# A change to a kernel

A Trainium2 kernel in Tile for eight cores. Each change is traced through the code before it is run; then its result is given, and at the end why.

## The inputs

From the reference program:

~~~python
D_MODEL = 1024
BATCH = 1
SEQ = 2048
DEPTH = 2
GRID_W = 64
CTX_LEN = 256
N_MIXERS = 2
N_RWKV = (DEPTH + N_MIXERS - 1) // N_MIXERS
N_MLA = DEPTH // N_MIXERS
NORM_EPS = 1e-6
RWKV_HEAD = 64
RWKV_HEADS = D_MODEL // RWKV_HEAD
DECAY_LORA = 64
ICLR_LORA = 64
GN_EPS = 64e-5
N_DIR = 2
MLA_HEADS = 16
QK_NOPE = 64
QK_ROPE = 32
V_HEAD = 64
Q_LORA = 384
KV_LORA = 256
MLA_GATE = MLA_HEADS * V_HEAD
MLA_IN = Q_LORA + KV_LORA + QK_ROPE + MLA_GATE
ROPE_THETA = 10000.0
Q_BLOCK = 128
kernel_name = 'hybrid_rwkv7_mla_dit_prefix'
_drawn_inputs = setup_float32
def setup_float32(seed: int = 0) -> dict:
    key = jax.random.key(0)
    ks = iter(jax.random.split(key, 40))
    nrm = lambda shape, scale: scale * jax.random.normal(next(ks), shape, jnp.float32)
    D, NR, NM = D_MODEL, N_RWKV, N_MLA
    return {
        'x': nrm((BATCH, SEQ, D), 1.0),
        'c': nrm((BATCH, D), 1.0),
        'ctx': nrm((BATCH, CTX_LEN, D), 1.0),
        'c_ctx': nrm((D,), 1.0),
        'norm_g': 1.0 + nrm((DEPTH, D), 0.05),
        'mod_w': nrm((DEPTH, D, 3 * D), 0.5 * D ** -0.5),
        'mod_b': nrm((DEPTH, 3 * D), 0.05),
        'rwkv_mu': jax.random.uniform(next(ks), (NR, 6, D), jnp.float32),
        'rwkv_w_in': nrm((NR, 4, D, D), D ** -0.5),
        'rwkv_w0': jax.random.uniform(next(ks), (NR, N_DIR, D), jnp.float32, -6.0, -1.0),
        'rwkv_w1': nrm((NR, N_DIR, D, DECAY_LORA), D ** -0.5),
        'rwkv_w2': nrm((NR, N_DIR, DECAY_LORA, D), 0.5 * DECAY_LORA ** -0.5),
        'rwkv_a0': nrm((NR, N_DIR, D), 0.1),
        'rwkv_a1': nrm((NR, N_DIR, D, ICLR_LORA), D ** -0.5),
        'rwkv_a2': nrm((NR, N_DIR, ICLR_LORA, D), 0.5 * ICLR_LORA ** -0.5),
        'rwkv_k_k': 0.85 + nrm((NR, D), 0.05),
        'rwkv_k_a': 1.0 + nrm((NR, D), 0.05),
        'rwkv_r_k': nrm((NR, RWKV_HEADS, RWKV_HEAD), 0.1),
        'rwkv_lnx_g': 1.0 + nrm((NR, D), 0.05),
        'rwkv_lnx_b': nrm((NR, D), 0.02),
        'rwkv_w_out': nrm((NR, D, D), D ** -0.5),
        'mla_w_in': nrm((NM, D, MLA_IN), D ** -0.5),
        'mla_q_norm_g': 1.0 + nrm((NM, Q_LORA), 0.05),
        'mla_w_qb': nrm((NM, Q_LORA, MLA_HEADS * (QK_NOPE + QK_ROPE)), Q_LORA ** -0.5),
        'mla_kv_norm_g': 1.0 + nrm((NM, KV_LORA), 0.05),
        'mla_w_kvb': nrm((NM, KV_LORA, MLA_HEADS * (QK_NOPE + V_HEAD)), KV_LORA ** -0.5),
        'mla_w_out': nrm((NM, MLA_GATE, D), MLA_GATE ** -0.5),
        'final_g': 1.0 + nrm((D,), 0.05),
    }
def setup_float32(seed=0):
    import zlib
    import numpy as np
    out = dict(_drawn_inputs(seed))
    spreads = {}
    factors = {'ctx': 3.32,
     'c_ctx': 4.531,
     'norm_g': 3.912,
     'rwkv_w1': 8.0,
     'rwkv_w2': 8.0,
     'rwkv_a0': 8.0,
     'rwkv_k_k': 3.102,
     'rwkv_k_a': 3.37,
     'rwkv_lnx_g': 8.0,
     'rwkv_lnx_b': 8.0,
     'mla_q_norm_g': 8.0,
     'mla_w_qb': 4.229,
     'mla_kv_norm_g': 8.0}
    for name, (base, spread) in spreads.items():
        noise = np.random.default_rng([zlib.crc32(name.encode()), seed]).standard_normal(out[name].shape)
        drawn = base * np.exp(spread * noise) if base else spread * noise
        out[name] = __import__('jax').numpy.asarray(drawn.astype(out[name].dtype))
    for name, factor in factors.items():
        out[name] = (out[name] * factor).astype(out[name].dtype)
    return out
def setup_inputs():
    return {k: jnp.asarray(v).astype(jnp.bfloat16) for k, v in setup_float32(0).items()}
~~~

## The kernel

This version passes the check below. Parts that the changes do not touch are left out, as marked.

~~~python
import math
from contextlib import ExitStack
import numpy as np
import concourse.bass as bass
from concourse import mybir
from concourse.kernels.custom_comms.mesh import (
    tile_mesh_allgather_device,
    tile_mesh_alltoall_device,
)
F32 = mybir.dt.float32
F32R = mybir.dt.float32r
F16 = mybir.dt.float16
BF16 = mybir.dt.bfloat16
ACTF = mybir.ActivationFunctionType
ALU = mybir.AluOpType
AX = mybir.AxisListType
RG = [list(range(8))]
# ... lines 18 to 39 left out
def _const_f16():
# ... lines 41 to 73 left out
    hi = (np.arange(128) % 64 >= 32).astype(np.float64)
# ... lines 75 to 92 left out
def kernel(tc, ins, outs):
    nc = tc.nc
    V, A, P, PE, SP = nc.vector, nc.scalar, nc.gpsimd, nc.tensor, nc.sync
    es = ExitStack()
    with es:
        _emit(tc, nc, V, A, P, PE, SP, ins, outs, es)
def _emit(tc, nc, V, A, P, PE, SP, ins, outs, es):
# ... lines 100 to 113 left out
    pid = SP.partition_id()
# ... lines 115 to 122 left out
        A.dma_start(out=vecs[row : row + n, :], in_=ap)
# ... lines 124 to 138 left out
    P.dma_start(out=cst[:], in_=cst_d[:, :])
    def C(k):
# ... lines 141 to 143 left out
    SP.dma_start(out=hm[:], in_=hm_d[bass.ds(pid, 1), :].partition_broadcast(128))
# ... lines 145 to 150 left out
    blkm = cpool.tile([128, 128], F32R, name="blkm")
    V.tensor_scalar_mul(blkm[:], C("blk"), 1.0 / 64)
    idf32 = cpool.tile([128, 128], F32, name="idf32")
    V.tensor_copy(idf32[:], C("id"))
    epsn = cpool.tile([128, 1], F32, name="epsn")
    V.memset(epsn[:], 1e-6)
    epsg = cpool.tile([128, 1], F32, name="epsg")
    V.memset(epsg[:], 64e-5)
    idb = cpool.tile([128, 128], BF16, name="idb")
    V.tensor_copy(idb[:], C("id"))
    keep = es.enter_context(tc.sbuf_pool(name="keep", bufs=1))
    xT = keep.tile([128, 8, 292], BF16, name="xT")
    gs = keep.tile([128, 8, 288], F16, name="gs")
    vT = keep.tile([128, 128], F32, name="vT")
    modT = keep.tile([128, 2, 2, 24], F32, name="modT")
    A0 = keep.tile([128, 2, 2, 8], F32, name="A0")
    def VC(key, i=0):
        c = rows[key] + i
        return vT[:, c : c + 1]
    w_qb = keep.tile([128, 3, 192], BF16, name="w_qb")
    w_kvb = keep.tile([128, 2, 256], BF16, name="w_kvb")
    w2 = keep.tile([128, 128], BF16, name="w2")
    a2 = keep.tile([128, 128], BF16, name="a2")
    st = ExitStack()
    tok = st.enter_context(tc.sbuf_pool(name="tok", bufs=1, side="right"))
    xr = tok.tile([128, 3, 1024], BF16, name="xr")
    x2d = ins["x"][0, :, :]
    c2d = ins["ctx"][0, :, :]
    V.memset(xr[:, 2, :], 0.0)
    SP.dma_start(out=xr[1:128, 0, :], in_=x2d[bass.ds(pid * 256, 127), :])
    SP.dma_start(out=xr[:, 1, :], in_=x2d[bass.ds(pid * 256 + 127, 128), :])
    SP.dma_start(out=xr[0:1, 2, :], in_=x2d[bass.ds(pid * 256 + 255, 1), :])
    SP.dma_start(out=xr[0:1, 0, :], in_=x2d[bass.ds((pid * 256 + 2047) % 2048, 1), :])
    SP.dma_start(out=xr[1:2, 2, :], in_=x2d[bass.ds((pid * 256 + 256) % 2048, 1), :])
    SP.dma_start(out=xr[2:3, 2, :], in_=c2d[bass.ds((pid * 32 + 255) % 256, 1), :])
    SP.dma_start(out=xr[3:35, 2, :], in_=c2d[bass.ds(pid * 32, 32), :])
    SP.dma_start(out=xr[35:36, 2, :], in_=c2d[bass.ds((pid * 32 + 32) % 256, 1), :])
    modw = tok.tile([128, 2, 8, 384], BF16, name="modw")
    for l in range(2):
        A.dma_start(out=modw[:, l, :, :], in_=ins["mod_w"][l, :, :].rearrange("(k p) c -> p k c", p=128))
    w1 = tok.tile([128, 8, 2, 64], BF16, name="w1")
    a1 = tok.tile([128, 8, 2, 64], BF16, name="a1")
    for d in range(2):
        A.dma_start(out=w1[:, :, d, :], in_=ins["rwkv_w1"][0, d, :, :].rearrange("(k p) r -> p k r", p=128))
        A.dma_start(out=a1[:, :, d, :], in_=ins["rwkv_a1"][0, d, :, :].rearrange("(k p) r -> p k r", p=128))
    w_in = {}
    for j in (1, 0, 2, 3):
        w_in[j] = tok.tile([128, 8, 1024], BF16, name="w_in", bufs=3)
        SP.dma_start(out=w_in[j][:], in_=ins["rwkv_w_in"][0, j, :, :].rearrange("(k p) c -> p k c", p=128))
    SP.dma_start(out=w2[:], in_=ins["rwkv_w2"][0, :, :, :].rearrange("d r c -> (d r) c"))
    SP.dma_start(out=a2[:], in_=ins["rwkv_a2"][0, :, :, :].rearrange("d r c -> (d r) c"))
    SP.dma_start(out=w_qb[:], in_=ins["mla_w_qb"][0, :, :].rearrange("(k p) c -> p k c", p=128))
# ... lines 203 to 209 stand in the diff
    hida = rkp.tile([128, 8, 2, 288], F16, name="hida")
    with tc.psum_pool(name="ps0", bufs=2) as ps0, tc.sbuf_pool(name="sc0", bufs=2, side="right") as sc0, tc.sbuf_pool(
        name="one0", bufs=1, side="right"
    ) as one0:
        pv = ps0.tile([128, 128], BF16, name="pv", bufs=1)
        PE.transpose(pv[:], vecs[:], idb[:])
# ... lines 216 to 218 left out
        A.activation(cs[:], csr, ACTF.Tanh, scale=0.5)
        V.scalar_tensor_tensor(cs[:], cs[:], 1.0, csr, ALU.add, ALU.mult)
# ... lines 221 to 223 left out
        for l in range(2):
            for b in range(3):
# ... lines 226 to 231 left out
                A.activation(mine[:, l, b, :], pm[:], ACTF.Identity, bias=VC("mod_b", l * 3 + b))
        allm = one0.tile([128, 8, 12], F32, name="allm")
        tile_mesh_allgather_device(
            tc, allm[:], mine[:].rearrange("p l b s -> p (l b s)"), "R p f -> S p R f", replica_groups=RG
        )
        amv = allm[:].rearrange("p r (l b s) -> p l s r b", l=2, b=3)
        for l in range(2):
            for s in range(2):
                V.tensor_copy(modT[:, l, s, :].rearrange("p (r b) -> p r b", b=3), amv[:, l, s])
        for l in range(2):
            g0 = rows["norm_g"] + l * 8
            for s in range(2):
                V.scalar_tensor_tensor(
                    A0[:, l, s, :], modT[:, l, s, 8:16], 1.0, vT[:, g0 : g0 + 8], ALU.add, ALU.mult
                )
        for k in range(8):
            px = ps0.tile([128, 292], BF16, name="px")
            for t, (n, o) in enumerate(((128, 0), (128, 128), (36, 256))):
                PE.transpose(px[:, o : o + n], xr[0:n, t, k * 128 : (k + 1) * 128], idb[0:n, 0:n])
            if k % 2:
                V.tensor_copy(xT[:, k, :], px[:])
            else:
                A.copy(xT[:, k, :], px[:])
        sq = one0.tile([128, 8, 292], F32R, name="sq")
        for k in range(8):
            A.activation(sq[:, k, :], xT[:, k, :], ACTF.Square)
# ... lines 258 to 263 left out
        for k in range(8):
            for s, (lo, hi) in enumerate(((0, 258), (258, 292))):
                V.scalar_tensor_tensor(
                    h[:, k, lo:hi], xT[:, k, lo:hi], A0[:, 0, s, k : k + 1], rstd[:, lo:hi], ALU.mult, ALU.mult
                )
                A.activation(h[:, k, lo:hi], h[:, k, lo:hi], ACTF.Identity, bias=modT[:, 0, s, k : k + 1])
# ... lines 270 to 274 left out
        for co, ho, n in ((0, 1, 256), (256, 259, 32)):
            P.tensor_copy(hc[:, :, co : co + n], h[:, :, ho : ho + n])
            V.tensor_add(xx[:, :, co : co + n], h[:, :, ho - 1 : ho - 1 + n], h[:, :, ho + 1 : ho + 1 + n])
        V.scalar_tensor_tensor(xx[:], xx[:], 0.5, hc[:], ALU.mult, ALU.subtract)
        hid = one0.tile([128, 2, 288], F16, name="hid")
        send = one0.tile([128, 8, 3, 288], F16, name="send")
        def lerp(j):
            lj = sc0.tile([128, 8, 288], F16, name="lerp")
            for k in range(8):
                V.scalar_tensor_tensor(lj[:, k, :], xx[:, k, :], VC("mu", j * 8 + k), hc[:, k, :], ALU.mult, ALU.add)
            return lj
        for i, (j, wt) in enumerate(((4, w1), (5, a1))):
            lj = lerp(j)
            pp = ps0.tile([128, 288], F32, name="pp", bufs=3)
            for k in range(8):
                PE.matmul(pp[:], lhsT=wt[:, k].rearrange("p d r -> p (d r)"), rhs=lj[:, k, :], start=(k == 0), stop=(k == 7))
            if i == 0:
                A.activation(hid[:, 0, :], pp[:], ACTF.Tanh)
            else:
                A.copy(hid[:, 1, :], pp[:])
        tile_mesh_allgather_device(tc, hida[:], hid[:], "R p j f -> S p R j f", replica_groups=RG)
        for j in (1, 0, 2, 3):
            lj = lerp(j)
            for m in range(8):
                pp = ps0.tile([128, 288], F32, name="pp", bufs=3)
                for k in range(8):
                    PE.matmul(
                        pp[:], lhsT=w_in[j][:, k, m * 128 : (m + 1) * 128], rhs=lj[:, k, :],
                        start=(k == 0), stop=(k == 7),
                    )
                if j < 3:
                    if m % 2:
                        A.copy(send[:, m, j, :], pp[:])
                    else:
                        V.tensor_copy(send[:, m, j, :], pp[:])
                else:
                    th = sc0.tile([128, 288], F32, name="th")
                    A.activation(th[:], pp[:], ACTF.Tanh, scale=0.5)
                    V.scalar_tensor_tensor(gs[:, m, :], th[:], 1.0, pp[:], ALU.add, ALU.mult)
# ... lines 314 to 336 stand in the diff
    idh = C("id")
    cx = hs.tile([128, 3, 256], F16, name="cx")
    for j in range(3):
        P.tensor_copy(cx[:, j, :].rearrange("p (r t) -> p r t", r=8), rkv[:, :, j, 256:288])
    hx = hs.tile([128, 2, 256], F16, name="hx")
    for j in range(2):
        P.tensor_copy(hx[:, j, :].rearrange("p (r t) -> p r t", r=8), hida[:, :, j, 256:288])
    def gv(j, g):
        return cx[:, j, :] if g == 0 else rkv[:, g - 1, j, 0:256]
# ... lines 346 to 352 left out
    ka = VC("rwkv_k_a")
    for hh in range(2):
        V.memset(cs[H[hh], hh, :], -0.5)
        V.tensor_scalar_mul(cs[H[hh], 1 - hh, 0:1], ka[H[hh]], 0.5)
        V.tensor_scalar(cs[H[hh], 1 - hh, 1:2], ka[H[hh]], -0.5, 1.0, ALU.mult, ALU.add)
    ka2 = hs.tile([128, 1], F32, name="ka2")
    V.tensor_scalar(ka2[:], ka, -1.0, 2.0, ALU.mult, ALU.add)
    kah = hs.tile([128, 1], F32, name="kah")
    V.tensor_scalar_mul(kah[:], ka, 0.5)
    rowm = hs.tile([128, 2], F32, name="rowm")
    V.tensor_copy(rowm[:], C("rowm"))
    blkrk = hs.tile([128, 128], F16, name="blkrk")
    V.tensor_scalar_mul(blkrk[:], C("blk"), VC("rwkv_r_k"))
    kk = hs.tile([128, 9, 256], F16, name="kk")
    base = hs.tile([128, 9, 2, 256], F16, name="base")
    ta = hs.tile([128, 9, 2, 256], F16, name="ta")
    PC = hs.tile([128, 2, 36], F32, name="PC")
    ys = hs.tile([128, 9, 256], F32R, name="ys")
    with tc.psum_pool(name="psA", bufs=3) as psA, tc.sbuf_pool(name="scA", bufs=3) as scA:
        for g in range(9):
            k = gv(1, g)
            sq = scA.tile([128, 256], F32R, name="ksq")
            A.activation(sq[:], k, ACTF.Square, scale=VC("rwkv_k_k"))
# ... lines 376 to 379 left out
            A.activation(nr[:], nr[:], ACTF.Abs_reciprocal_sqrt)
            V.scalar_tensor_tensor(kk[:, g, :], k, VC("rwkv_k_k"), nr[:], ALU.mult, ALU.mult)
            for hh in range(2):
                P.tensor_copy(base[H[hh], g, 1 - hh, :], k[H[hh]])
                V.tensor_copy(base[H[hh], g, hh, :], kk[H[hh], g, :])
    with ExitStack() as e2:
        mps = e2.enter_context(tc.psum_pool(name="mps", bufs=4))
        wps = e2.enter_context(tc.psum_pool(name="wps", bufs=1))
        lvp = e2.enter_context(tc.psum_pool(name="lvp", bufs=1))
# ... lines 389 to 395 stand in the diff
                for b in range(NW):
                    t = w1p.tile([128, 4, 64], F16, name="W1_%d_%d_%d" % (d, lv, b))
                    P.memset(t[:], 0.0)
                    W1[d, lv, b] = t
        seen = [0, 0]
        state = {}
        def mp(shape, dt=F32):
            return mps.tile(shape, dt, name="mp")
        def sp(shape, dt=F32):
            return mps.tile(shape, dt, name="mp")
        def prep0(d, g):
            u = state[d, g] = {}
            r = gv(0, g)
            pw = mp([128, 2, 256])
            PE.matmul(pw[:, 0, :], lhsT=w2[H[d], :], rhs=hv(0, g)[H[d]], start=True, stop=True)
            PE.matmul(pw[:, 1, :], lhsT=a2[H[d], :], rhs=hv(1, g)[H[d]], start=True, stop=True)
            sg = wk.tile([128, 256], F32, name="sg", bufs=2)
            A.activation(sg[:], pw[:, 0, :], ACTF.Tanh, scale=0.5, bias=par[:, d : d + 1])
            V.tensor_scalar(sg[:], sg[:], 0.5, 0.5, ALU.mult, ALU.add)
            A.activation(ta[:, g, d, :], pw[:, 1, :], ACTF.Tanh, scale=0.5, bias=par[:, 2 + d : 3 + d])
            yield
            cum = wk.tile([128, 256], F32, name="cum", bufs=2)
            if d == 0:
                V.tensor_tensor_scan(cum[:], C("scan"), sg[:], 0.0, ALU.mult, ALU.add)
            else:
                V.tensor_tensor_scan(cum[:, ::-1], C("scan"), sg[:, ::-1], 0.0, ALU.mult, ALU.add)
            E1 = wk.tile([128, 4, 65], F32, name="E1", bufs=2)
            if d == 0:
                P.memset(E1[:, :, 0:1], 1.0)
                inc, exc, pcc = E1[:, :, 1:65], E1[:, :, 0:64], 64
            else:
                P.memset(E1[:, :, 64:65], 1.0)
                inc, exc, pcc = E1[:, :, 0:64], E1[:, :, 1:65], 0
            A.activation(inc, c4(cum[:]), ACTF.Exp, scale=-THETA)
            E3 = wk.tile([128, 4, 64], F32, name="E3", bufs=2)
            A.activation(E3[:], c4(cum[:]), ACTF.Exp, scale=THETA)
            PCg = PC[:, d, 4 * g : 4 * g + 4]
            yield
            coef = wk.tile([128, 2, 256], F16, name="coef", bufs=2)
            for s_ in range(2):
                V.tensor_scalar(coef[:, s_, :], ta[:, g, d, :], cs[:, s_, 0:1], cs[:, s_, 1:2], ALU.mult, ALU.add)
            AR = u["AR"] = wk.tile([128, 4, 2, 64], F32R, name="AR", bufs=6)
            V.tensor_mul(AR[:, :, 0, :], c4(kk[:, g, :]), exc)
            P.tensor_mul(AR[:, :, 1, :], c4(r), inc)
            BK = wk.tile([128, 4, 2, 64], F16, name="BK", bufs=2)
            V.tensor_mul(
                BK[:].rearrange("p c s t -> p s c t"),
                base[:, g].rearrange("p s (c t) -> p s c t", c=4),
# ... lines 444 to 466 stand in the diff
            AR, KB = u["AR"], u["KB"]
            wm = C("wm%d" % d).unsqueeze(1).to_broadcast([128, 4, 128])
            Wp = [mp([128, 4, 128]) for hh in range(2)]
            for c in range(4):
                for hh in range(2):
                    PE.matmul(
                        Wp[hh][:, c, :],
                        lhsT=KB[H[hh], c].rearrange("p a t -> p (a t)"),
                        rhs=AR[H[hh], c].rearrange("p a t -> p (a t)"),
                        start=True, stop=True,
                    )
            return [lambda hh=hh: V.tensor_mul(u["W"][hh][:], Wp[hh][:], wm) for hh in range(2)]
# ... lines 479 to 484 stand in the diff
                h = H[hh]
                PE.matmul(
                    ti[h].rearrange("p q c t -> p (q c) t"), lhsT=idh[h, h], rhs=i8[h], start=True, stop=False,
                    skip_group_check=True,
                )
# ... lines 490 to 501 left out
            b0 = C("b0_%d" % d).rearrange("p (q t) -> p q t", q=2).unsqueeze(2).to_broadcast([128, 2, 4, 64])
            return [lambda: V.tensor_mul(u["TT"][:], ti[:], b0)]
        def p_tv(pair):
            tpv = mp([128, 2, 4, 64], F16)
            for i, (d, g) in enumerate(pair):
                v4 = c4(gv(2, g))
                for c in range(4):
                    for hh in range(2):
                        PE.transpose(tpv[H[1 - hh], i, c, :], v4[H[hh], c, :], idh[H[hh], H[hh]])
            return [
                lambda i=i, u=u, hh=hh: A.copy(state[u]["VG"][H[1 - hh], :, hh, :], tpv[H[1 - hh], i])
                for i, u in enumerate(pair)
                for hh in range(2)
# ... lines 515 to 520 stand in the diff
                        PE.transpose(tpa[H[hh], i, c, :], state[u]["at"][H[hh], c, :], idh[H[hh], H[hh]])
# ... lines 522 to 527 stand in the diff
                        tpb[:, i, c, :], state[u]["KBp"][H[hh], c].rearrange("p s t -> p (s t)"), idh[H[hh], H[hh]]
                    )
            return [lambda i=i, u=u: A.copy(state[u]["KBT"][:, hh], tpb[:, i]) for i, u in enumerate(pair)]
        def p_ak(pair):
            pk = mp([128, 2, 4, 64])
            for i, u_ in enumerate(pair):
                u = state[u_]
                for c in range(4):
                    for hh in range(2):
                        PE.matmul(
                            pk[H[hh], i, c, :], lhsT=u["W"][hh][H[1 - hh], c, 0:64], rhs=u["VG"][H[1 - hh], c, hh, :],
                            start=True, stop=True,
                        )
            return [lambda i=i, u=u: A.copy(state[u]["X"][:, :, 64:128], pk[:, i]) for i, u in enumerate(pair)]
        class Lv:
            pass
        def lv_up(d, g, lv):
            u = state[d, g]
            TT, W = u["TT"], u["W"]
# ... lines 547 to 554 left out
            for c in range(4):
                for hh in range(2):
                    PE.matmul(
                        up[H[hh], c, :], lhsT=W[hh][H[hh], c, 0:64], rhs=tcol(TT[H[hh], 0, c, :], oT, n, nb),
# ... lines 559 to 561 left out
            L.w1 = W1[d, lv, seen[d] % NW]
# ... lines 563 to 565 left out
        def lv_w1(d, g, lv, L):
            up, n, nb, oT, w1 = L.up, L.n, L.nb, L.oT, L.w1
            w1v = tall(w1[:], oT, n, nb)
            if lv == 4:
                A.activation(w1v, up, ACTF.Copy, scale=rowm[:, d : d + 1])
            else:
                lm = C("lv%d_%d" % (d, lv))
# ... lines 573 to 581 left out
        def lv_id(d, g, lv, L):
            if lv in ACC:
                TT = state[d, g]["TT"]
                for q, off in ((0, L.oT), (1, L.oTT)):
                    for hh in range(2):
                        h = H[hh]
                        PE.matmul(
                            L.dl[h, q].rearrange("p c (b t) -> p (c b) t", b=L.nb), lhsT=idh[h, h],
                            rhs=tall(TT[h, q], off, L.n, L.nb), start=(q == 0), stop=False, skip_group_check=True,
                        )
        def lv_dl(d, g, lv, L):
            TT = state[d, g]["TT"]
            acc = lv in ACC
            n, nb, w1 = L.n, L.nb, L.w1
            for c in range(4):
                for hh in range(2):
                    PE.matmul(
                        L.dl[H[hh], 0, c, :], lhsT=TT[H[hh], 1, c, :], rhs=tcol(w1[H[hh], c, :], L.oT, n, nb),
                        start=not acc, stop=True, skip_group_check=True,
                    )
                for hh in range(2):
                    PE.matmul(
                        L.dl[H[hh], 1, c, :], lhsT=w1[H[hh], c, :], rhs=tcol(TT[H[hh], 1, c, :], L.oTT, n, nb),
                        start=not acc, stop=True, skip_group_check=True,
                    )
            t0 = TT[:]
# ... lines 608 to 617 left out
        visited = set()
        done = []
        def t_pq(d, g):
            u = state[d, g]
            TT, X, vg = u["TT"], u["X"], u["VG"]
            pq = sp([128, 4, 128])
# ... lines 624 to 630 stand in the diff
        def t_pm(d, g):
            u = state[d, g]
            Q, kbt, W = u["Q"], u["KBT"], u["W"]
            pm = sp([128, 2, 4, 64])
            for c in range(4):
                for hh in range(2):
                    PE.matmul(pm[H[hh], 0, c, :], lhsT=Q[H[hh], c, :], rhs=kbt[H[hh], hh, c, :], start=True, stop=True)
                for hh in range(2):
# ... lines 639 to 646 stand in the diff
            ]
        def s_upd(d, g, c):
            with tc.high_priority(offset=400):
                s_upd0(d, g, c)
        def s_upd0(d, g, c):
            u = state[d, g]
            s_new = u["S"][:, c, :]
            if prev[d] is None:
                V.memset(s_new, 0.0)
            else:
                s_old, pc, pt = prev[d]
# ... lines 658 to 664 stand in the diff
            for d, g in pair:
                u = state[d, g]
                u["np"] = npt
                for c in range(4):
                    for hh in range(2):
                        PE.matmul(
                            npt[H[hh], d, c, :], lhsT=u["KBT"][:, hh, c, :], rhs=u["VG"][:, c, hh, :],
# ... lines 672 to 675 left out
        def t_ch(pair, i):
            for d, g in pair:
                u = state[d, g]
                c = i if d == 0 else 3 - i
                npt = u["np"]
                for hh in range(2):
                    PE.matmul(
                        npt[H[hh], d, c, :], lhsT=u["MM"][H[hh], c, :], rhs=u["S"][H[hh], c, :],
                        start=False, stop=True, skip_group_check=True,
                    )
                prev[d] = (u["S"][:, c, :], PC[:, d, 4 * g + c : 4 * g + c + 1], npt[:, d, c, :])
            if i < 3:
                return [lambda d=d, g=g: s_upd(d, g, i + 1 if d == 0 else 2 - i) for d, g in pair]
            return []
        def t_py(d, g):
            u = state[d, g]
# ... lines 692 to 700 left out
            for c in range(4):
                for hh in range(2):
                    PE.matmul(
                        py[H[hh], c, :], lhsT=u["S"][H[hh], c, :], rhs=u["RQ"][H[hh], c, :],
                        start=False, stop=True, skip_group_check=True,
                    )
            pyf = py[:].rearrange("p c t -> p (c t)")
            if g in visited:
                done.append(g)
# ... lines 710 to 715 stand in the diff
            a, b = prep0(*pair[0]), prep0(*pair[1])
            more = True
            while more:
                more = False
                for x in (a, b):
                    if next(x, 0) is None:
                        more = True
                yield
        def p0_all(i):
            for _ in p0_gen(pairs[i]):
                pass
        def slots(i):
            sl = [[] for _ in range(10)]
            if i > 0:
                t = pairs[i - 1]
                sl[0] += [lambda: t_pq(*t[0])]
                sl[1] += [lambda: t_pq(*t[1])]
                sl[2] += [lambda: t_pm(*t[0])]
                sl[3] += [lambda: t_pm(*t[1]), lambda: t_N(t)]
                for c in range(4):
                    sl[4 + c] += [lambda c=c: t_ch(t, c)]
                sl[8] += [lambda: t_py(*t[0])]
                sl[9] += [lambda: t_py(*t[1])]
            if i + 1 < 9:
                n = pairs[i + 1]
                sl[0] += [lambda: p_W(*n[0])]
                sl[1] += [lambda: p_W(*n[1])]
                sl[2] += [lambda: p_tv(n)]
                sl[3] += [lambda: p_ti(*n[0])]
                sl[4] += [lambda: p_ti(*n[1])]
                sl[5] += [lambda: p_ta(n)]
                sl[6] += [lambda: p_tb(n, 0)]
                sl[7] += [lambda: p_tb(n, 1)]
                sl[8] += [lambda: p_ak(n)]
            if i + 2 < 9:
                a, b = [prep0(*u) for u in pairs[i + 2]]
# ... lines 752 to 757 stand in the diff
        wpt = wps.tile([128, 512], F32, name="wpt")
        def keep_warm(n):
            PE.matmul(wpt[:, 0:n], lhsT=idh, rhs=warm[:, 0:n], start=True, stop=True, skip_group_check=True)
        def emit(fs):
            out = []
            for f in fs:
                out += f() or []
            return out
        def flush(ev):
            for f in ev:
                f()
        with tc.manual_schedule(engines={mybir.EngineType.PE}):
            p0_all(0)
            p0_all(1)
            n = pairs[0]
            for u in n:
                flush(p_W(*u))
            flush(p_tv(n))
            for u in n:
                flush(p_ti(*u))
            flush(p_ta(n))
            flush(p_tb(n, 0))
            flush(p_tb(n, 1))
            flush(p_ak(n))
            ev = []
            for i in range(9):
                sl = slots(i)
                for lv in range(5):
                    Ls = [lv_up(*u, lv) for u in pairs[i]]
                    with tc.high_priority(offset=400):
                        for u, L in zip(pairs[i], Ls):
                            lv_w1(*u, lv, L)
                    flush(ev)
                    ev = emit(sl[2 * lv])
                    if lv >= 3:
                        keep_warm(256)
                    for u, L in zip(pairs[i], Ls):
                        lv_id(*u, lv, L)
                    for u, L in zip(pairs[i], Ls):
                        lv_dl(*u, lv, L)
                    flush(ev)
# ... lines 799 to 850 stand in the diff
    qall = l1.tile([128, 3, 8, 256], F16, name="qall")
    kvall = l1.tile([128, 2, 8, 288], F16, name="kvall")
    kpall = l1.tile([128, 8, 288], F16, name="kpall")
    cosT = l1.tile([128, 2048], F16, name="cosT")
    sinT = l1.tile([128, 2048], F16, name="sinT")
    SP.dma_start(out=cosT[64:96, :], in_=cosq_d[:, :])
    SP.dma_start(out=sinT[96:128, :], in_=sinq_d[:, :])
    cosO = l1.tile([128, 256], F32, name="cosO")
    sinO = l1.tile([128, 256], F32, name="sinO")
    SP.dma_start(out=cosO[64:96, :], in_=cos_d[:, bass.ds(pid * 256, 256)])
    SP.dma_start(out=sinO[64:96, :], in_=sin_d[:, bass.ds(pid * 256, 256)])
    gB = l1.tile([128, 1024], F32, name="gB")
    at = es.enter_context(tc.sbuf_pool(name="at", bufs=1))
    sm = es.enter_context(tc.sbuf_pool(name="sm", bufs=2))
    psx = es.enter_context(tc.psum_pool(name="psx", bufs=2))
    nps = [0]
# ... lines 867 to 873 left out
    with tc.sbuf_pool(name="sc1", bufs=2) as sc1, tc.sbuf_pool(name="one1", bufs=1) as one1:
        g0h = one1.tile([128, 2, 8], F32, name="g0h")
        V.tensor_scalar_mul(g0h[:], modT[:, 0, :, 16:24], 0.5)
        og = one1.tile([128, 8, 288], F16, name="og")
        for k in range(0, 8, 2):
            V.tensor_mul(og[:, k : k + 2, :], orecv[:, k : k + 2, :], gs[:, k : k + 2, :])
        for m in range(8):
            pp = newP()
            for k in range(8):
                PE.matmul(pp[:, 0:288], lhsT=w_out0[:, k, m * 128 : (m + 1) * 128], rhs=og[:, k, :], start=(k == 0), stop=(k == 7))
            for s, (lo, hi, xo) in enumerate(((0, 256, 1), (256, 288, 259))):
                V.scalar_tensor_tensor(
                    x1T[:, m, lo:hi], pp[:, lo:hi], g0h[:, s, m : m + 1], xT[:, m, xo : xo + hi - lo],
                    ALU.mult, ALU.add,
# ... lines 888 to 890 left out
        for k in range(8):
            A.activation(sq[:, k, :], x1T[:, k, :], ACTF.Square)
# ... lines 893 to 896 left out
        A.activation(rstd[:], pss, ACTF.Abs_reciprocal_sqrt, scale=1.0 / 1024, bias=epsn[:])
        h1 = one1.tile([128, 8, 288], F16, name="h1")
        for k in range(8):
            ht = sc1.tile([128, 288], F32, name="ht")
            V.tensor_mul(ht[:], x1T[:, k, :], rstd[:])
            for s, (lo, hi) in enumerate(((0, 256), (256, 288))):
                sc, bi = A0[:, 1, s, k : k + 1], modT[:, 1, s, k : k + 1]
                if k % 2:
                    A.activation(h1[:, k, lo:hi], ht[:, lo:hi], ACTF.Identity, bias=bi, scale=sc)
                else:
                    P.tensor_scalar(h1[:, k, lo:hi], ht[:, lo:hi], sc, bi, ALU.mult, ALU.add)
        def proj(lo, hi, n):
# ... lines 909 to 915 stand in the diff
            s2 = one1.tile([128, nt, n], F32R, name="s2" + key)
            for i in range(nt):
                pp = proj(col0 + i * 128, col0 + (i + 1) * 128, n)
                A.activation(s2[:, i, :], pp[:, 0:n], ACTF.Square)
                V.tensor_copy(raw[:, i, :], pp[:, 0:n])
# ... lines 921 to 924 left out
            A.activation(rs[:], ps[:, 0:n], ACTF.Abs_reciprocal_sqrt, scale=1.0 / (128 * nt), bias=epsn[:])
            for i in range(nt):
                V.scalar_tensor_tensor(dst[:, i, :], raw[:, i, :], VC(key, i), rs[:], ALU.mult, ALU.mult)
        kvl = one1.tile([128, 2, 288], F16, name="kvl")
        latent(384, 2, 288, "kv_g", kvl)
        kpl = one1.tile([128, 288], F16, name="kpl")
# ... lines 931 to 937 stand in the diff
        kt2 = one1.tile([128, 256], F32, name="kt2")
        V.tensor_mul(kt1[64:96, :], pk[64:96, 0:256], cosO[64:96, :])
        V.tensor_mul(kt2[64:96, :], pk2[64:96, 0:256], sinO[64:96, :])
        V.tensor_add(kpl[64:96, 0:256], kt1[64:96, :], kt2[64:96, :])
        V.tensor_copy(kpl[64:96, 256:288], pk[64:96, 256:288])
        tile_mesh_allgather_device(tc, kvall[:], kvl[:], "R p k f -> S p k R f", replica_groups=RG)
        tile_mesh_allgather_device(tc, kpall[64:96], kpl[64:96, :], "R p f -> S p R f", replica_groups=RG)
        ql = one1.tile([128, 3, 256], F16, name="ql")
        latent(0, 3, 256, "q_g", ql)
        tile_mesh_allgather_device(tc, qall[:], ql[:], "R p k f -> S p k R f", replica_groups=RG)
        for m in range(8):
            pp = proj(672 + m * 128, 672 + (m + 1) * 128, 256)
            th = sc1.tile([128, 256], F32, name="th")
            A.activation(th[:], pp[:, 0:256], ACTF.Tanh, scale=0.5)
            V.scalar_tensor_tensor(gs1[:, m, :], th[:], 1.0, pp[:, 0:256], ALU.add, ALU.mult)
# ... lines 953 to 957 left out
        for k in range(8):
            gcol = sc1.tile([128, 128], F32, name="gcol")
            V.tensor_scalar_mul(gcol[:], ones32[:], modT[:, 1, 0, 16 + k : 17 + k])
            px = newP()[:, 0:128]
            PE.matmul(px, lhsT=gcol[:], rhs=idf32[:], start=True, stop=True)
            A.activation(gB[:, k * 128 : (k + 1) * 128], px, ACTF.Copy, scale=0.5)
    wls.close()
# ... lines 965 to 968 left out
    _attention(tc, nc, V, A, P, PE, SP, l1, at, sm, psx, newS, C, w_qb, w_kvb, cosT, sinT, qall, kvall, kpall, gs1, gB,
               x1k, SCALE, ins, outs)
def _attention(tc, nc, V, A, P, PE, SP, l1, at, sm, psx, newS, C, w_qb, w_kvb, cosT, sinT, qall, kvall, kpall, gs1, gB,
               x1k, SCALE, ins, outs):
    idh = C("id")
    with ExitStack() as ea:
        pep = ea.enter_context(tc.sbuf_pool(name="pep", bufs=4))
        fin = ea.enter_context(tc.sbuf_pool(name="fin", bufs=1))
# ... lines 977 to 979 left out
        SP.dma_start(out=w_out1[:], in_=ins["mla_w_out"][0, :, :].rearrange("(k p) c -> p k c", p=128))
        fgB = fin.tile([128, 1024], BF16, name="fgB")
        SP.dma_start(out=fgB[:], in_=ins["final_g"][:].partition_broadcast(128))
        qT = at.tile([128, 2, 2048], F16, name="qT")
        kT = at.tile([128, 2, 2304], F16, name="kT")
        va = at.tile([128, 18, 2, 65], F16, name="va")
        nid = at.tile([128, 128], F16, name="nid")
        wq = at.tile([128, 2, 3, 128], BF16, name="wq")
        wk = at.tile([128, 2, 128], BF16, name="wk")
        wkv4 = w_kvb[:].rearrange("p k (h e) -> p k h e", h=2)
        V.tensor_copy(wk[:].rearrange("p k (h e) -> p k h e", h=2), wkv4[:, :, :, 0:64])
        for hh in range(2):
# ... lines 992 to 1001 left out
        def q_prep(b, hh):
            sl = slice(b * 512, b * 512 + 512)
# ... lines 1004 to 1014 left out
        for b in range(3):
            lo, hi = b * 1024, min(2304, b * 1024 + 1024)
            pk = newS()
# ... lines 1018 to 1045 left out
        def maxpass(blk):
            half, hb, hh = blk
            mx = sm.tile([128, 4], F16, name="mx")
            for qt in range(4):
                q = qs(half, hb, hh, 96)[:, qt, :]
                mp = sm.tile([128, 3], F32, name="mp")
# ... lines 1052 to 1114 left out
        def output(half):
# ... lines 1116 to 1119 left out
            for n in range(2):
# ... lines 1121 to 1125 left out
                sl = slice(n * 512, n * 512 + 512)
# ... lines 1127 to 1158 left out
~~~

## The check

Each version is built for the chip and then run in the instruction-level simulator with its race detector on. The run must end, and the outputs must be finite and agree with the reference within bounds. A version can fail by a data race, a semaphore race, a deadlock, NaN or inf, wrong values, a read of memory that it has not written, or a refusal by the build. The simulator fills memory that was never written with NaN and refuses most reads of bytes that still belong to an earlier tile. Tile gives a tile its slot at its first write; tiles of one tag take their slots in the order in which the code first writes them, while other ready work may be reordered; a deadlock over slots is found when the kernel is built.

## Change 1, to the kernel above

~~~diff
--- before.py
+++ after.py
@@ -203,7 +203,6 @@
     SP.dma_start(out=w_kvb[:], in_=ins["mla_w_kvb"][0, :, :].rearrange("(k p) c -> p k c", p=128))
     hp = es.enter_context(tc.sbuf_pool(name="exch", bufs=1))
     osend = hp.tile([128, 8, 288], F16, name="osend")
-    orecv = hp.tile([128, 8, 288], F16, name="orecv")
     rk = ExitStack()
     rkp = rk.enter_context(tc.sbuf_pool(name="rkp", bufs=1))
     rkv = rkp.tile([128, 8, 3, 288], F16, name="rkv")
@@ -314,23 +313,22 @@
             if j == 2:
                 tile_mesh_alltoall_device(tc, rkv[:], send[:], "R p S j f -> S p R j f", replica_groups=RG)
     st.close()
+    wls = ExitStack()
+    wl = wls.enter_context(tc.sbuf_pool(name="wl", bufs=1, side="right"))
+    w_out0 = wl.tile([128, 8, 1024], BF16, name="w_out0")
+    w_inA = wl.tile([128, 8, 672], BF16, name="w_inA")
+    w_pesw = wl.tile([128, 8, 32], BF16, name="w_pesw")
+    SP.dma_start(out=w_out0[:], in_=ins["rwkv_w_out"][0, :, :].rearrange("(k p) c -> p k c", p=128))
+    SP.dma_start(out=w_inA[:], in_=ins["mla_w_in"][0, :, 0:672].rearrange("(k p) c -> p k c", p=128))
+    SP.dma_start(out=w_pesw[:, :, 0:16], in_=ins["mla_w_in"][0, :, 656:672].rearrange("(k p) c -> p k c", p=128))
+    SP.dma_start(out=w_pesw[:, :, 16:32], in_=ins["mla_w_in"][0, :, 640:656].rearrange("(k p) c -> p k c", p=128))
     tap("rkv", rkv[:])
     tap("hida", hida[:])
     with tc.sbuf_pool(name="hs", bufs=1) as hs:
         _rwkv_heads(tc, nc, V, A, P, PE, SP, hs, C, VC, vT, rows, rkv, hida, w2, a2, osend, blkr, blkm, epsg)
     rk.close()
     tap("osend", osend[:])
-    tile_mesh_alltoall_device(tc, orecv[:], osend[:], "R p S f -> S p R f", replica_groups=RG)
-    wls = ExitStack()
-    wl = wls.enter_context(tc.sbuf_pool(name="wl", bufs=1, side="right"))
-    w_out0 = wl.tile([128, 8, 1024], BF16, name="w_out0")
-    w_in1 = wl.tile([128, 8, 1696], BF16, name="w_in1")
-    w_pesw = wl.tile([128, 8, 32], BF16, name="w_pesw")
-    SP.dma_start(out=w_out0[:], in_=ins["rwkv_w_out"][0, :, :].rearrange("(k p) c -> p k c", p=128))
-    SP.dma_start(out=w_in1[:], in_=ins["mla_w_in"][0, :, :].rearrange("(k p) c -> p k c", p=128))
-    SP.dma_start(out=w_pesw[:, :, 0:16], in_=ins["mla_w_in"][0, :, 656:672].rearrange("(k p) c -> p k c", p=128))
-    SP.dma_start(out=w_pesw[:, :, 16:32], in_=ins["mla_w_in"][0, :, 640:656].rearrange("(k p) c -> p k c", p=128))
-    _layer1(tc, nc, V, A, P, PE, SP, pid, hp, es, C, VC, wls, orecv, gs, xT, modT, A0, w_out0, w_in1, w_pesw, w_qb, w_kvb,
+    _layer1(tc, nc, V, A, P, PE, SP, pid, hp, es, C, VC, wls, osend, gs, xT, modT, A0, w_out0, w_inA, w_pesw, w_qb, w_kvb,
             onesr, ones32, idf32, epsn, cos_d, sin_d, cosq_d, sinq_d, ins, outs)
 def _rwkv_heads(tc, nc, V, A, P, PE, SP, hs, C, VC, vT, rows, rkv, hida, w2, a2, osend, blkr, blkm, epsg):
     H = [slice(0, 64), slice(64, 128)]
@@ -389,7 +387,7 @@
         nps = e2.enter_context(tc.psum_pool(name="nps", bufs=1))
         wk = e2.enter_context(tc.sbuf_pool(name="wk", bufs=3))
         w1p = e2.enter_context(tc.sbuf_pool(name="w1p", bufs=1))
-        NW = 2
+        NW = 1
         W1 = {}
         for d in range(2):
             for lv in range(5):
@@ -444,23 +442,20 @@
                 coef[:].rearrange("p s (c t) -> p s c t", c=4),
             )
             yield
-            KB = u["KB"] = wk.tile([128, 4, 2, 64], F32R, name="KB", bufs=4)
+            KB = u["KB"] = wk.tile([128, 4, 2, 64], F32R, name="KB", bufs=2)
             (P if d else V).tensor_mul(KB[:], BK[:], E3[:].unsqueeze(2).to_broadcast([128, 4, 2, 64]))
-            at16 = u["at"] = wk.tile([128, 4, 64], F16, name="at16", bufs=4)
+            at16 = u["at"] = wk.tile([128, 4, 64], F16, name="at16", bufs=2)
             P.tensor_mul(at16[:], c4(kk[:, g, :]), exc)
             yield
             P.tensor_copy(PCg, E1[:, :, pcc])
             EP = wk.tile([128, 4, 64], F16, name="EP", bufs=2)
             P.tensor_mul(EP[:], E3[:], PCg.unsqueeze(2).to_broadcast([128, 4, 64]))
-            KBp = u["KBp"] = wk.tile([128, 4, 2, 64], F16, name="KBp", bufs=4)
+            KBp = u["KBp"] = wk.tile([128, 4, 2, 64], F16, name="KBp", bufs=2)
             P.tensor_mul(KBp[:], BK[:], EP[:].unsqueeze(2).to_broadcast([128, 4, 2, 64]))
             yield
         def p1_alloc(u):
             u["VG"] = wk.tile([128, 4, 2, 64], F16, name="VG", bufs=6)
             u["W"] = [wk.tile([128, 4, 128], F16, name="W%d" % hh, bufs=6) for hh in range(2)]
-            u["TT"] = wk.tile([128, 2, 4, 64], F16, name="TT", bufs=6)
-            u["X"] = wk.tile([128, 4, 128], F16, name="X", bufs=6)
-            u["KBT"] = wk.tile([128, 2, 4, 64], F16, name="KBT", bufs=6)
         def p_W(d, g):
             u = state[d, g]
             p1_alloc(u)
@@ -479,6 +474,7 @@
         def p_ti(d, g):
             u = state[d, g]
             W = u["W"]
+            u["TT"] = wk.tile([128, 2, 4, 64], F16, name="TT", bufs=4)
             ti = mp([128, 2, 4, 64])
             i8 = C("id64").unsqueeze(1).to_broadcast([128, 8, 64])
             for hh in range(2):
@@ -515,6 +511,8 @@
             ]
         def p_ta(pair):
             tpa = mp([128, 2, 4, 64], F16)
+            for u in pair:
+                state[u]["X"] = wk.tile([128, 4, 128], F16, name="X", bufs=4)
             for i, u in enumerate(pair):
                 for c in range(4):
                     for hh in range(2):
@@ -522,6 +520,9 @@
             return [lambda i=i, u=u: A.copy(state[u]["X"][:, :, 0:64], tpa[:, i]) for i, u in enumerate(pair)]
         def p_tb(pair, hh):
             tpb = mp([128, 2, 4, 64], F16)
+            if hh == 0:
+                for u in pair:
+                    state[u]["KBT"] = wk.tile([128, 2, 4, 64], F16, name="KBT", bufs=4)
             for i, u in enumerate(pair):
                 for c in range(4):
                     PE.transpose(
@@ -624,7 +625,7 @@
             for c in range(4):
                 for hh in range(2):
                     PE.matmul(pq[H[hh], c, :], lhsT=TT[H[hh], 1, c, :], rhs=X[H[hh], c, :], start=True, stop=True)
-            Q = u["Q"] = wk.tile([128, 4, 64], F16, name="Q", bufs=4)
+            Q = u["Q"] = wk.tile([128, 4, 64], F16, name="Q", bufs=2)
             return [lambda: A.copy(Q[:], pq[:, :, 0:64])] + [
                 lambda hh=hh: A.copy(vg[H[hh], :, hh, :], pq[H[hh], :, 64:128]) for hh in range(2)
             ]
@@ -639,8 +640,8 @@
                     PE.matmul(
                         pm[H[hh], 1, c, :], lhsT=Q[H[hh], c, :], rhs=W[hh][H[hh], c, 64:128], start=True, stop=True
                     )
-            MM = u["MM"] = wk.tile([128, 4, 64], F16, name="MM", bufs=4)
-            RQ = u["RQ"] = wk.tile([128, 4, 64], F16, name="RQ", bufs=4)
+            MM = u["MM"] = wk.tile([128, 4, 64], F16, name="MM", bufs=2)
+            RQ = u["RQ"] = wk.tile([128, 4, 64], F16, name="RQ", bufs=2)
             return [
                 lambda: A.copy(MM[:], pm[:, 0]),
                 lambda: V.tensor_add(RQ[:], pm[:, 1], u["AR"][:, :, 1, :].bitcast(F32)),
@@ -658,7 +659,7 @@
                 V.scalar_tensor_tensor(s_new, s_old, pc, pt, ALU.mult, ALU.add)
         def t_N(pair):
             for d, g in pair:
-                state[d, g]["S"] = wk.tile([128, 4, 64], F16, name="S", bufs=4)
+                state[d, g]["S"] = wk.tile([128, 4, 64], F16, name="S", bufs=2)
                 s_upd(d, g, 0 if d == 0 else 3)
             npt = nps.tile([128, 2, 4, 64], F32, name="np")
             first = True
@@ -710,6 +711,46 @@
                 return [lambda: V.tensor_add(ys[:, g, :], pyf, ys[:, g, :].bitcast(F32))]
             visited.add(g)
             return [lambda: A.copy(ys[:, g, :], pyf)]
+        def ogv(g):
+            return osend[:, :, 256:288] if g == 0 else osend[:, g - 1, 0:256]
+        def gr(ap, g):
+            return ap.rearrange("p (r t) -> p r t", r=8) if g == 0 else ap
+        rbs, ycs, y2s = {}, {}, {}
+        def bo_a(g):
+            kd = wk.tile([128, 256], F16, name="kd", bufs=2)
+            P.tensor_add(kd[:], ta[:, g, 0, :], ta[:, g, 1, :])
+            P.tensor_scalar(kd[:], kd[:], kah[:], ka2[:], ALU.mult, ALU.add)
+            rb = rbs[g] = wk.tile([128, 256], F16, name="rb", bufs=2)
+            P.tensor_mul(rb[:], gv(0, g), gv(1, g))
+            V.tensor_mul(rb[:], rb[:], kd[:])
+        def bo_b(g):
+            pbn = mp([128, 256])
+            PE.matmul(pbn[:], lhsT=blkrk[:], rhs=rbs[g][:], start=True, stop=True)
+            def ev():
+                V.tensor_mul(ogv(g), gr(pbn[:], g), gr(gv(2, g), g))
+                P.tensor_scalar_add(ogv(g), ogv(g), VC("rwkv_lnx_b"))
+            return [ev]
+        def gn_a(g):
+            pmn = mp([128, 256])
+            PE.matmul(pmn[:], lhsT=blkm[:], rhs=ys[:, g, :], start=True, stop=True)
+            def ev():
+                yc = ycs[g] = wk.tile([128, 256], F32, name="yc", bufs=3)
+                V.tensor_sub(yc[:], ys[:, g, :].bitcast(F32), pmn[:])
+                y2 = y2s[g] = wk.tile([128, 256], F32R, name="y2", bufs=2)
+                A.activation(y2[:], yc[:], ACTF.Square)
+            return [ev]
+        def gn_b(g, E):
+            pvr = mp([128, 256])
+            PE.matmul(pvr[:], lhsT=blkm[:], rhs=y2s[g][:], start=True, stop=True)
+            def ev():
+                vr = wk.tile([128, 256], F32, name="vr", bufs=2)
+                A.activation(vr[:], pvr[:], ACTF.Abs_reciprocal_sqrt, bias=epsg[:])
+                yc = ycs[g]
+                E.tensor_mul(yc[:], yc[:], vr[:])
+                V.scalar_tensor_tensor(ogv(g), gr(yc[:], g), VC("rwkv_lnx_g"), ogv(g), ALU.mult, ALU.add)
+            return [ev]
+        BO = {1: [0], 4: [5], 5: [4], 6: [6], 7: [3, 7, 2], 8: [8, 1]}
+        GN = {7: [5, 4, 0], 8: [6, 3]}
         order = [list(range(9)), [0] + list(range(8, 0, -1))]
         pairs = [[(d, order[d][i]) for d in range(2)] for i in range(9)]
         def p0_gen(pair):
@@ -752,6 +793,12 @@
                 for k_ in range(5):
                     sl[4 + k_] += [lambda: next(a, None)]
                     sl[5 + k_] += [lambda: next(b, None)]
+            for k_, g in enumerate(BO.get(i, [])):
+                sl[1 + 2 * k_] += [lambda g=g: bo_a(g)]
+                sl[4 + 2 * k_] += [lambda g=g: bo_b(g)]
+            for k_, g in enumerate(GN.get(i, [])):
+                sl[2 * k_] += [lambda g=g: gn_a(g)]
+                sl[2 * k_ + 3] += [lambda g=g: gn_b(g, P)]
             return sl
         warm = hs.tile([128, 256], F16, name="warm")
         V.memset(warm[:], 0.0)
@@ -799,52 +846,35 @@
                     ev = emit(sl[2 * lv + 1])
                     if lv >= 3:
                         keep_warm(256)
+            t = pairs[8]
             flush(ev)
-            t = pairs[8]
             for u in t:
                 flush(t_pq(*u))
+            ev = gn_a(7) + gn_a(2)
             for u in t:
                 flush(t_pm(*u))
+            flush(ev)
             t_N(t)
-            for c in range(4):
-                flush(t_ch(t, c))
+            flush(t_ch(t, 0))
+            ev = gn_b(7, P)
+            flush(t_ch(t, 1))
+            flush(ev)
+            ev = gn_b(2, P)
+            flush(t_ch(t, 2))
+            flush(ev)
+            flush(t_ch(t, 3))
             for u in t:
                 flush(t_py(*u))
-    with tc.psum_pool(name="yps", bufs=2) as yps, tc.sbuf_pool(name="yk", bufs=3) as yk:
-        for g in done:
-            pmn = yps.tile([128, 256], F32, name="pmn")
-            PE.matmul(pmn[:], lhsT=blkm[:], rhs=ys[:, g, :], start=True, stop=True)
-            yc = yk.tile([128, 256], F32, name="yc")
-            V.tensor_sub(yc[:], ys[:, g, :].bitcast(F32), pmn[:])
-            y2 = yk.tile([128, 256], F32R, name="y2")
-            A.activation(y2[:], yc[:], ACTF.Square)
-            pvr = yps.tile([128, 256], F32, name="pvr")
-            PE.matmul(pvr[:], lhsT=blkm[:], rhs=y2[:], start=True, stop=True)
-            vr = yk.tile([128, 256], F32, name="vr")
-            A.activation(vr[:], pvr[:], ACTF.Abs_reciprocal_sqrt, bias=epsg[:])
-            yn = yk.tile([128, 256], F32, name="yn")
-            P.tensor_mul(yn[:], yc[:], vr[:])
-            P.tensor_scalar(yn[:], yn[:], VC("rwkv_lnx_g"), VC("rwkv_lnx_b"), ALU.mult, ALU.add)
-            rb = yk.tile([128, 256], F16, name="rb")
-            kd = yk.tile([128, 256], F16, name="kd")
-            V.tensor_add(kd[:], ta[:, g, 0, :], ta[:, g, 1, :])
-            V.tensor_scalar(kd[:], kd[:], kah[:], ka2[:], ALU.mult, ALU.add)
-            V.tensor_mul(rb[:], gv(0, g), gv(1, g))
-            V.tensor_mul(rb[:], rb[:], kd[:])
-            pbn = yps.tile([128, 256], F32, name="pbn")
-            PE.matmul(pbn[:], lhsT=blkrk[:], rhs=rb[:], start=True, stop=True)
-            bv = yk.tile([128, 256], F32, name="bv")
-            V.tensor_mul(bv[:], pbn[:], gv(2, g))
-            if g == 0:
-                V.tensor_add(
-                    osend[:, :, 256:288], yn[:].rearrange("p (r t) -> p r t", r=8), bv[:].rearrange("p (r t) -> p r t", r=8)
-                )
-            else:
-                V.tensor_add(osend[:, g - 1, 0:256], yn[:], bv[:])
-def _layer1(tc, nc, V, A, P, PE, SP, pid, hp, es, C, VC, wls, orecv, gs, xT, modT, A0, w_out0, w_in1, w_pesw, w_qb, w_kvb,
+            flush(gn_a(8) + gn_a(1))
+            flush(gn_b(8, V) + gn_b(1, P))
+def _layer1(tc, nc, V, A, P, PE, SP, pid, hp, es, C, VC, wls, osend, gs, xT, modT, A0, w_out0, w_inA, w_pesw, w_qb, w_kvb,
             onesr, ones32, idf32, epsn, cos_d, sin_d, cosq_d, sinq_d, ins, outs):
     SCALE = 1.0 / math.sqrt(96.0)
     l1 = es.enter_context(tc.sbuf_pool(name="l1", bufs=1))
+    orecv = l1.tile([128, 8, 288], F16, name="orecv")
+    tile_mesh_alltoall_device(tc, orecv[:], osend[:], "R p S f -> S p R f", replica_groups=RG)
+    w_inB = wls.enter_context(tc.sbuf_pool(name="wlB", bufs=1, side="right")).tile([128, 8, 1024], BF16, name="w_inB")
+    SP.dma_start(out=w_inB[:], in_=ins["mla_w_in"][0, :, 672:1696].rearrange("(k p) c -> p k c", p=128))
     x1T = l1.tile([128, 8, 288], F32, name="x1T")
     x1k = l1.tile([128, 2, 1024], F32, name="x1k")
     gs1 = l1.tile([128, 8, 256], F16, name="gs1")
@@ -909,7 +939,8 @@
             pp = newP()
             m = hi - lo
             for k in range(8):
-                PE.matmul(pp[0:m, 0:n], lhsT=w_in1[:, k, lo:hi], rhs=h1[:, k, 0:n], start=(k == 0), stop=(k == 7))
+                lw = w_inA[:, k, lo:hi] if hi <= 672 else w_inB[:, k, lo - 672 : hi - 672]
+                PE.matmul(pp[0:m, 0:n], lhsT=lw, rhs=h1[:, k, 0:n], start=(k == 0), stop=(k == 7))
             return pp
         def latent(col0, nt, n, key, dst):
             raw = one1.tile([128, nt, n], F32, name="raw" + key)
@@ -931,7 +962,7 @@
         pk = newS()[:, 0:288]
         pk2 = newS()[:, 0:288]
         for k in range(8):
-            PE.matmul(pk[64:96, :], lhsT=w_in1[:, k, 640:672], rhs=h1[:, k, :], start=(k == 0), stop=(k == 7))
+            PE.matmul(pk[64:96, :], lhsT=w_inA[:, k, 640:672], rhs=h1[:, k, :], start=(k == 0), stop=(k == 7))
         for k in range(8):
             PE.matmul(pk2[64:96, 0:256], lhsT=w_pesw[:, k, :], rhs=h1[:, k, 0:256], start=(k == 0), stop=(k == 7))
         kt1 = one1.tile([128, 256], F32, name="kt1")
~~~

### Trace

1. The hunks in order.
 - `orecv` leaves pool `exch`.
 - The weights move ahead of the heads: `w_out0`, `w_inA` (columns 0 to 672) and `w_pesw`, right side. The all-to-all into `orecv` leaves this place.
 - `NW` goes from 2 to 1, so there is one `W1` tile per direction and level.
 - `KB`, `at16` and `KBp` go from 4 slots to 2.
 - `TT`, `X` and `KBT` go from 6 to 4 and are created in `p_ti`, `p_ta` and `p_tb`.
 - `Q`, `MM`, `RQ` and `S` go from 4 to 2.
 - New `bo_a`, `bo_b`, `gn_a` and `gn_b` use tag `mp` in PSUM, write `osend` and enter `slots`. The tail loop is replaced.
 - `_layer1` gets `orecv` in `l1`, the exchange, and `w_inB` (columns 672 to 1696). `proj` and `pk` choose a half.

2. Weights. Does any projection straddle column 672? `latent(384, 2, ...)` ends at 640, `latent(0, 3, ...)` at 384 and `pk` uses 640:672, all in `w_inA`. The gate calls start at 672 + 128m and end by 1696, so they index `w_inB` 0 to 1024. The DMA of `w_inB` is written before its readers. `st.close()` precedes the new right-side pool, and `wlB` nests inside `wls`. `orecv` is written by the exchange before `og` reads it. Closed.

3. `NW = 1`. `seen[d] % 1` is 0, and `W1[d, lv, 0]` exists and was zeroed. Each visit of one (d, lv) takes the same view `tall(w1[:], oT, n, nb)`, provided the left-out assignment of these depends only on d and lv. The next visit's write waits on the previous `lv_dl` reads through the tracked dependencies.

4. `KB`, `at16`, `KBp`. Can pair 1's preparation block pair 0 at the start? `p0_all(0)` takes both slots and `p0_all(1)` writes the third `KB` before `p_W(pairs[0])` appears in the code. On PE the order is four `pw` pairs of matmuls, then `Wp`. The second pair's `pw` matmuls need `mp` slots (four exist) and not `KB`. The `KB` write on VectorE or GpSimd waits for `p_W` of pair 0, which needs only pair 0's `KB`, `AR` and an `mp` slot released by the Tanh activations. Work on those engines that is ready may pass the blocked write. There is no cycle. In iteration i, `next(a)` runs in slots 4 to 8: the fourth call writes `KB` and `at16` in slot 7, the fifth `KBp` in slot 8; `b` is one later. Their predecessors are read in slots 0 and 1 (`p_W`), 5 (`p_ta`), and 6 and 7 (`p_tb`). Closed.

5. `TT`, `X`, `KBT` with 4 slots. In iteration i the new `TT` comes in slots 3 and 4, while `t_pq` of pair i-1 read the old one in slots 0 and 1. `X` is new in slot 5, with its old readers in slots 0 and 1. `KBT` is new in slot 6, with its old readers `t_pm` in 2 and 3 and `t_N` in 3. Two pairs live means four tiles, which fits. `Q` is written after slots 0 and 1 and read in 2 and 3 of the same iteration. `MM` and `RQ` are read by slots 7 and 9 before the next iteration's `t_pm`. None of these tags has a new tile whose first write reads its predecessor.

6. `S` with 2 slots. Does that last property hold here? `t_N` runs
`state[d, g]["S"] = wk.tile([128, 4, 64], F16, name="S", bufs=2)` followed by `s_upd(d, g, 0 if d == 0 else 3)`. In `s_upd0` the first write of the new tile is
`V.scalar_tensor_tensor(s_new, s_old, pc, pt, ALU.mult, ALU.add)` with `s_old, pc, pt = prev[d]`.
`t_ch` sets `prev[d] = (u["S"][:, c, :], PC..., npt[:, d, c, :])`, so `s_old` lies in the previous pair's `S` tile of that direction.
 - Pair 0: `prev[d] is None`, so two memsets start tile S1 (d=0) in slot 0 and S2 (d=1) in slot 1. The four `t_ch` rounds fill the other columns. After the last, `prev[0]` is S1 column 3 and `prev[1]` is S2 column 0.
 - Pair 1, d=0: tile S3 needs a slot at its first write, which is the instruction that reads S1 column 3. S1 is released only after all its accessors, and this instruction is one of them. So S3 cannot get slot 0 before it has itself run.
 - Can S3 take slot 1? S2 is released only after the d=1 update that reads `prev[1]`. That is the first write of S4, the same tag and later in the code. Tiles of one tag are first written in code order, so S4 waits behind S3. Even without that order S4 would need a slot, and both are taken.
 - With 4 slots, S3 and S4 took slots 2 and 3, and S1 and S2 were freed for pair 2.

7. Could anything break that cycle? `high_priority(offset=400)` changes only priority. `t_py` of pair 0 reads S1 and S2 in slots 8 and 9 of iteration 1, earlier than pair 1's `t_N` in iteration 2, so those readers are not what holds them. The remaining holder is the update itself. The cycle depends on no timing and arises at the second `t_N`.

8. New epilogue work, briefly. Groups 4 and 5 finish at pair 5, whose `t_py` runs in iteration 6, before `GN[7]`. Groups 3 and 6 finish in iteration 7, before `GN[8]`. 7 and 2 finish in iteration 8 with the `flush(ev)` after the loop, and 8 and 1 at the end. `bo_b` writes each `ogv(g)` before `gn_b` reads it, and `ta` has both directions in time (pair 8 is prepared in iteration 6, used by `BO[8]`). GpSimd's operands, `kd`, `rb`, `yc`, `vr` and `osend` among them, are all SBUF, respecting the Trainium skill's PSUM page, which denies GpSimd any PSUM access. `pbn`, `pmn` and `pvr` are read by VectorE or ScalarE, one PSUM tensor per instruction. Closed.

9. Weighing. The weight split, the epilogue order and the other shrunken tags close. The `S` tag does not: the first write of the third tile needs a slot held by a tile that the same instruction reads, and the only other slot waits on a later write of the same tag. This is certain on every schedule and is met while slots are allocated at build time. The forecast is a deadlock over slots reported by the build.

Verdict before the run: it deadlocks (chance of passing: 4 in 100).

### Result

The version deadlocked.

~~~text
concourse.bass_interp.DeadlockException: Deadlock detected!
Tile rb_5294 (needed by I-5295, InstTensorTensor from kernel.py::724) is waiting for a slot of tag 'rb' (without tag= or offset=, a tile's tag is its name) of pool 'wk' (bufs=2); all of that tag's slots are held by rb_3938, rb_4616.
Tile S_2727 (needed by I-2728, InstTensorScalarPtr from kernel.py::659) is waiting for a slot of tag 'S' (without tag= or offset=, a tile's tag is its name) of pool 'wk' (bufs=2); all of that tag's slots are held by S_2055, S_2057.
Tile E1_3555 (needed by I-3556, InstMemset from kernel.py::422) is waiting for a slot of tag 'E1' (without tag= or offset=, a tile's tag is its name) of pool 'wk' (bufs=2); all of that tag's slots are held by E1_2887, E1_2933.
Tile np_2731 (needed by I-2732, InstMatmult from kernel.py::671) is waiting for a slot of tag 'np' (without tag= or offset=, a tile's tag is its name) of pool 'nps' (bufs=1); all of that tag's slots are held by np_2059.
If the tiles on a line above must be live at the same time, raise bufs= for their tag or give some of them another tag.
Core 0, ins I-2730, InstTensorScalarPtr from kernel.py::659 deadlocked waiting for instruction I-2728, InstTensorScalarPtr from kernel.py::659 to start in instruction I-2730
Core 0, ins I-2733, InstMatmult from kernel.py::671 deadlocked waiting for instruction I-2732, InstMatmult from kernel.py::671 to start in instruction I-2733
Core 0, ins I-2734, InstMatmult from kernel.py::671 deadlocked waiting for instruction I-2732, InstMatmult from kernel.py::671 to start in instruction I-2734
Core 0, ins I-2736, InstMatmult from kernel.py::671 deadlocked waiting for instruction I-2732, InstMatmult from 
~~~

## Trying a fix

Step 6 found this: `S_2727`, needed by I-2728 at line 659, is its third tile, and `S_2055` and `S_2057` hold both slots. The `np`, `E1` and `rb` lines likely follow from that; the message is cut. Three slots suffice, because direction 0's update releases the slot that direction 1's new tile needs.

~~~diff
--- before.py
+++ after.py
@@ -660,5 +660,5 @@
         def t_N(pair):
             for d, g in pair:
-                state[d, g]["S"] = wk.tile([128, 4, 64], F16, name="S", bufs=2)
+                state[d, g]["S"] = wk.tile([128, 4, 64], F16, name="S", bufs=3)
                 s_upd(d, g, 0 if d == 0 else 3)
             npt = nps.tile([128, 2, 4, 64], F32, name="np")
~~~

The third `S` tile takes the spare slot and the fourth takes the first tile's, whose readers in `t_py` and the update are written earlier; each later tile repeats this. The `rb`, `yc` and `y2` tiles have at most as many live as slots. The cost is 512 bytes per partition in `wk`; the SBUF total rests on left-out lines. A space shortage, or a second fault in the new epilogue that the deadlock hid, remains the main risk, and a modest one. Chance of passing: 80 in 100.

The patched version passed the check.

The run confirms that three `S` slots let the build order every instruction and that the results hold in the simulator; the patched version was not run on a chip. The patch cures the fault and adds no order beyond what the shared tag needs. It gives up one of the two `S` slots that the change saved. It does not test two slots under a separate tag for each direction, and the left-out lines behind the space total were not shown.

## Why change 1 failed

The rule that decides the case is the stated one: Tile gives a tile its slot at its first write, and tiles of one tag are first written in the order in which the code writes them. A first write that reads an older tile of its tag therefore needs a slot while that tile is still held. Before the change `S` had `bufs=4`, which left pair 1 two free slots beside pair 0's two tiles.

On a chip. The build stops while the instructions are being ordered, so no program exists and nothing reaches a chip.

The trace in hindsight. Step 6 decided it, by following `prev[d]` back to the previous pair's tile, and step 7 placed it at the second `t_N`.

The patched version passes, so in the simulator the other shrunken tags and the new epilogue, which steps 4, 5 and 8 closed, hold together with three `S` slots; no run tested them one by one. Step 3 leaned on left-out lines for the `W1` view and said so; the pass supports it.

To carry over. When a change lowers `bufs` for a tag that carries a value from one tile to the next, check whether the new tile's first write reads the old one. One such chain, or several that share a tag, needs at least one slot beyond the old tiles still held, so that the next first write can take place.
